# A change to a kernel

A Trainium2 kernel in Tile. Each change is traced through the code before it is run; then its result is given, and at the end why.

## The inputs

From the reference program:

~~~python
D_MODEL = 2048
BATCH = 1
SEQ = 512
DEPTH = 1
CONV_WIDTH = 3
CONV_GROUPS = 8
D_CONV = D_MODEL // 2
HGRN_HEADS = 8
HGRN_DK = 128
HGRN_DV = (D_MODEL // 2) // HGRN_HEADS
D_HGRN_K = HGRN_HEADS * HGRN_DK
D_HGRN_V = HGRN_HEADS * HGRN_DV
CHUNK = 64
D_FF = ((8 * D_MODEL // 3 + 255) // 256) * 256
N_MOD = 6
EPS = 1e-6
SPLITS = (D_CONV, D_CONV, D_CONV, D_HGRN_K, D_HGRN_K, D_HGRN_V, D_HGRN_V, D_MODEL, D_MODEL)
D_IN = sum(SPLITS)
kernel_name = "hybrid_conv_hgrn2_gated_merge_block"
_drawn_inputs = setup_inputs
def setup_inputs(seed: int = 0) -> dict:
    key = jax.random.key(seed)
    ks = jax.random.split(key, 20)
    def nrm(k, shape, fan_in):
        return jax.random.normal(k, shape, jnp.float32) * (fan_in ** -0.5)
    def gain(k, shape):
        return 1.0 + 0.02 * jax.random.normal(k, shape, jnp.float32)
    return {
        "x": jax.random.normal(ks[0], (BATCH, SEQ, D_MODEL), jnp.float32),
        "c": jax.random.normal(ks[1], (BATCH, D_MODEL), jnp.float32),
        "w_ada": nrm(ks[2], (DEPTH, D_MODEL, N_MOD * D_MODEL), D_MODEL) * 0.5,
        "b_ada": 0.02 * jax.random.normal(ks[3], (DEPTH, N_MOD * D_MODEL), jnp.float32),
        "norm_mix_g": gain(ks[4], (DEPTH, D_MODEL)),
        "w_in": nrm(ks[5], (DEPTH, D_MODEL, D_IN), D_MODEL),
        "conv_w": nrm(ks[6], (DEPTH, CONV_WIDTH, D_CONV), CONV_WIDTH),
        "lb_param": jax.random.normal(ks[7], (DEPTH + 1, D_HGRN_K), jnp.float32),
        "gnorm_g": gain(ks[8], (DEPTH, HGRN_DV)),
        "w_conv_out": nrm(ks[9], (DEPTH, D_CONV, D_MODEL), D_CONV),
        "w_hgrn_out": nrm(ks[10], (DEPTH, D_HGRN_V, D_MODEL), D_HGRN_V),
        "w_o": nrm(ks[11], (DEPTH, D_MODEL, D_MODEL), D_MODEL),
        "norm_ffn_g": gain(ks[12], (DEPTH, D_MODEL)),
        "w_ffn_gate": nrm(ks[13], (DEPTH, D_MODEL, D_FF), D_MODEL),
        "w_ffn_up": nrm(ks[14], (DEPTH, D_MODEL, D_FF), D_MODEL),
        "w_ffn_down": nrm(ks[15], (DEPTH, D_FF, D_MODEL), D_FF),
        "norm_final_g": gain(ks[16], (D_MODEL,)),
    }
def setup_inputs(seed=0):
    import zlib
    import numpy as np
    out = dict(_drawn_inputs(seed))
    spreads = {}
    factors = {'norm_mix_g': 7.437,
     'lb_param': 21.726,
     'gnorm_g': 200.0,
     'norm_ffn_g': 64.0,
     'norm_final_g': 24.111}
    for name, (base, spread) in spreads.items():
        noise = np.random.default_rng([zlib.crc32(name.encode()), seed]).standard_normal(out[name].shape)
        drawn = base * np.exp(spread * noise) if base else spread * noise
        out[name] = __import__('jax').numpy.asarray(drawn.astype(out[name].dtype))
    for name, factor in factors.items():
        out[name] = (out[name] * factor).astype(out[name].dtype)
    return out
~~~

## The kernel

This version passes the check below. Parts that the changes do not touch are left out, as marked.

~~~python
from contextlib import ExitStack
import concourse.bass as bass
import concourse.tile as tile
from concourse import mybir
from concourse._compat import with_exitstack
F32 = mybir.dt.float32
F32R = mybir.dt.float32r
U32 = mybir.dt.uint32
AF = mybir.ActivationFunctionType
ALU = mybir.AluOpType
P = 128
T = 512
D = 2048
KC = 16
EPS = 1e-6
LEVELS = (32, 16, 8, 4, 2, 1)
NLV = len(LEVELS) + 1
LOOK = 2
ULOOK = 2
MODS_RATE = 0.8
NS = 7
EARLY = 3
HCB = 5
COL_C = 0
COL_B = 16
COL_GM = 112
COL_GF = 128
COL_GL = 144
COL_GN = 160
COL_LB = 161
COL_CW = 177
NCOL = 201
GUARD_T = 2.0 ** -32
GUARD_A = 2.0 ** 64 - 2.0 ** 40
GUARD_C = -64.0 * 0.6931471805599453 / GUARD_A
@with_exitstack
def hybrid_block_kernel(ctx: ExitStack, tc: tile.TileContext, xt, cols, wam, war, wst, win, wco, who, wo, wg, wu, wd,
                        cf, out):
    nc = tc.nc
    cnt = [0]
    def nm(s):
        cnt[0] += 1
        return f"{s}{cnt[0]}"
    pp = ctx.enter_context(tc.tile_pool(name="persist", bufs=1, reuse_waits="tile"))
    xpool = ctx.enter_context(tc.tile_pool(name="xact", bufs=8, reuse_waits="tile"))
    s1 = ctx.enter_context(ExitStack())
    r1 = ctx.enter_context(ExitStack())
    cp = r1.enter_context(tc.tile_pool(name="const", bufs=1, side="right", reuse_waits="tile"))
    wmp = r1.enter_context(tc.tile_pool(name="wmod", bufs=2, side="right", reuse_waits="tile"))
    wp = s1.enter_context(tc.tile_pool(name="wts", bufs=3, reuse_waits="tile"))
    bpool = s1.enter_context(tc.tile_pool(name="actb", bufs=5, reuse_waits="tile"))
    opool = r1.enter_context(tc.tile_pool(name="acto", bufs=8, side="right", reuse_waits="tile"))
    hpool = s1.enter_context(tc.tile_pool(name="acth", bufs=16, reuse_waits="tile"))
    pools = {"x": xpool, "b": bpool, "o": opool, "h": hpool}
    def psum_pools(stack, *kinds):
        return [stack.enter_context(tc.tile_pool(name=f"{k}ps{nm('')}", bufs=n, space=bass.MemoryType.PSUM, reuse_waits="tile"))
                for k, n in kinds]
# ... lines 58 to 60 left out
    def act(dt=F32, shape=(P, 2, T), g="b"):
        return pools[g].tile(list(shape), dt, tag="act" + g, name=nm(g))
    def aux(shape=(P, T)):
        return psp["aux"].tile(list(shape), F32, tag="aux", name=nm("x"))
    def mmt(shape=(P, 2, T)):
        return psp["mm"].tile(list(shape), F32, tag="mm", name=nm("m"))
    V, S, G, TE = nc.vector, nc.scalar, nc.gpsimd, nc.tensor
    cfs = cp.tile([P, 640 + 64 * NLV], F32, name="cfs")
    ones = pp.tile([P, P], F32, name="ones")
    col = pp.tile([P, NCOL], F32, name="col")
# ... lines 71 to 76 left out
    csil = cp.tile([P, KC], F32, name="csil")
    modc = pp.tile([P, 96], F32, name="modc")
    lbc = cp.tile([P, 64], F32, name="lbc")
    smat = cp.tile([P, 2, 4, P], F32, name="smat")
    epsc = pp.tile([P, 1], F32, name="epsc")
    rt = pp.tile([P, T], F32, name="rt")
    accs = pp.tile([P, T], F32, name="accs")
    rowt = rt
    G.memset(epsc, EPS)
    def flat(t):
        return t.rearrange("p a b -> p (a b)")
    wlist = []
    wstate = {"dma": 0, "prep": 0, "use": 0, "raw": {}, "hl": {}}
    def w_dma():
        i = wstate["dma"]
        if i >= len(wlist):
            return
        raw = wp.tile([P, 1024], F32, tag="raw", name=nm("wr"))
        nw = wlist[i].shape[-1]
        nc.sync.dma_start(raw[:, 0:nw], wlist[i])
        wstate["raw"][i] = raw
        wstate["dma"] = i + 1
    def w_prep():
# ... lines 100 to 104 left out
        raw = wstate["raw"].pop(i)
        hi = wp.tile([P, 4, 256], F32R, tag="hi", name=nm("wh"))
        lo = wp.tile([P, 4, 256], F32R, tag="lo", name=nm("wl"))
# ... lines 108 to 112 left out
    def next_w(look=LOOK):
        i = wstate["use"]
        while wstate["prep"] <= min(i + look, len(wlist) - 1):
            w_prep()
        while wstate["dma"] <= min(i + look + 1, len(wlist) - 1):
            w_dma()
        wstate["use"] = i + 1
        return wstate["hl"].pop(i)
    background = []
    slow = {"gen": None, "rate": 0.0, "credit": 0.0}
    def slow_step(k=None):
        slow["credit"] += slow["rate"]
        while slow["gen"] is not None and (slow["credit"] >= 1.0 or k == "all"):
            slow["credit"] -= 1.0
            try:
                next(slow["gen"])
            except StopIteration:
                slow["gen"] = None
    def bg(n=1):
        slow_step()
        for _ in range(n):
            while background:
                try:
                    next(background[0])
                    break
                except StopIteration:
                    background.pop(0)
    def drain():
        while background:
            bg()
    def split(src, g="b"):
        hi, lo = act(F32R, g=g), act(F32R, g=g)
        S.copy(flat(hi), flat(src))
        V.tensor_tensor(flat(lo), flat(src), flat(hi).bitcast(F32), op=ALU.subtract)
        return hi, lo
    def kslice(pairs, kc):
        hi, lo = pairs[kc // 2]
        return hi[:, kc % 2, :], lo[:, kc % 2, :]
    ALL = slice(0, T)
    HALF = (slice(0, T // 2), slice(T // 2, T))
    def mm3(ps, w, kc, n, a, first, last, tok=ALL):
        hi, lo = w
        ah, al = a[0][:, tok], a[1][:, tok]
        wh = hi[:, kc, n * P:(n + 1) * P]
        wl = lo[:, kc, n * P:(n + 1) * P]
        TE.matmul(ps, wh, ah, start=first, stop=False)
        TE.matmul(ps, wh, al, start=False, stop=False)
        TE.matmul(ps, wl, ah, start=False, stop=last)
    def proj(pairs, nkq, k0=0, nbg=1):
        ps = mmt()
        for kq in range(nkq):
            w = next_w()
            for kc in range(4):
                a = kslice(pairs, k0 + kq * 4 + kc)
                for n in range(2):
                    mm3(ps[:, n, :], w, kc, n, a, kq == 0 and kc == 0, kq == nkq - 1 and kc == 3)
            bg(nbg)
        return ps
    def proj_tok(pairs, tok, hook):
        ps = mmt()
        for kq in range(4):
            w = next_w()
            for kc in range(4):
                a = kslice(pairs, kq * 4 + kc)
                for n in range(2):
                    mm3(ps[:, n, tok], w, kc, n, a, kq == 0 and kc == 0, kq == 3 and kc == 3, tok)
            hook()
        return ps
    def rstd(ps, n, t, tok=ALL):
        S.activation(t[:, tok], ps, AF.Sqrt, bias=epsc, scale=1.0 / n)
        V.reciprocal(t[:, tok], t[:, tok])
        return t
    def bc2(a):
        return a.unsqueeze(1).to_broadcast([P, 2, T])
    def winblk(j):
        return [win[j, kq] for kq in range(4)]
# ... lines 189 to 212 left out
        sq = act()
# ... lines 214 to 223 left out
    def mods_mm(n):
        aps = aux()
        for kq in range(4):
            wt = act(g="o")
            nc.sync.dma_start(flat(wt), wam[n, kq])
            wv = flat(wt).rearrange("p (k n) -> p k n", k=4)
            for k in range(4):
                TE.matmul(aps[32 * k:32 * k + 32, 0:256], c32v[:, kq * 4 + k, :], wv[:, k, :],
                          start=(kq == 0), stop=(kq == 3), skip_group_check=True)
        arow = smat[:, n % 2, 0:2, :].rearrange("p a b -> p (a b)")
        S.copy(arow, aps[:, 0:256])
        return arow
    def mods_h(n, arow):
# ... lines 237 to 239 left out
        scol = cp.tile([P, 6], F32, name=nm("scol"), tag="scol", bufs=3)
# ... lines 241 to 259 left out
        for i, ps in enumerate((pq, pf, pg)):
# ... lines 261 to 266 left out
    V.tensor_tensor(lt, col[:, COL_LB:COL_LB + 8], col[:, COL_LB + 8:COL_LB + 16], op=ALU.max)
    V.tensor_tensor(lbc[:, 8:16], col[:, COL_LB:COL_LB + 8], lt, op=ALU.subtract)
    V.tensor_tensor(lbc[:, 16:24], col[:, COL_LB + 8:COL_LB + 16], lt, op=ALU.subtract)
    S.activation(lbc[:, 8:24], lbc[:, 8:24], AF.Exp)
    V.tensor_tensor(lbc[:, 24:32], lbc[:, 8:16], lbc[:, 16:24], op=ALU.add)
# ... lines 272 to 276 left out
    def vproj():
        ps = mmt((P, 4, 256))
        for kq in range(4):
            hi, lo = next_w()
            for kc in range(4):
                ah, al = kslice(h, kq * 4 + kc)
                f, l = kq == 0 and kc == 0, kq == 3 and kc == 3
                for t in range(4):
                    ts_ = slice(t * P, (t + 1) * P)
                    TE.matmul(ps[:, t, :], ah[:, ts_], hi[:, kc, :], start=f and t % 2 == 0, stop=False, skip_group_check=True)
                    TE.matmul(ps[:, t, :], al[:, ts_], hi[:, kc, :], start=False, stop=False, skip_group_check=True)
                    TE.matmul(ps[:, t, :], ah[:, ts_], lo[:, kc, :], start=False, stop=l, skip_group_check=True)
            bg()
        return ps
    def evac_qfg(hp, pq, pf, pg):
        E = act(g="x")
        S.activation(flat(E), flat(pf), AF.Exp, scale=-1.0)
        q = act(g="x")
        S.activation(flat(q), flat(pq), AF.Silu)
        sg = act(g="x")
        S.activation(flat(sg), flat(pg), AF.Silu)
        return q, E, sg
    def evac_v(ps):
        v = act(F32, (P, 4, 256), g="x")
        S.copy(flat(v), flat(ps))
        return v
    o_t = []
    def core(hp, q, E, sg, v):
# ... lines 305 to 310 left out
        for e in range(2):
            hd = 2 * hp + e
            V.tensor_scalar(f[:, e, :], f[:, e, :], olb[:, hd:hd + 1], lbv[:, hd:hd + 1], op0=ALU.mult, op1=ALU.add)
        a = act()
        V.tensor_scalar(flat(a), flat(f), GUARD_T, GUARD_A, op0=ALU.is_lt, op1=ALU.mult)
        lf = act()
        V.scalar_tensor_tensor(flat(lf), flat(a), 1.0, flat(f), op0=ALU.add, op1=ALU.mult)
        S.activation(flat(lf), flat(lf), AF.Ln)
        V.scalar_tensor_tensor(flat(lf), flat(a), GUARD_C, flat(lf), op0=ALU.mult, op1=ALU.add)
# ... lines 320 to 322 left out
        L = act(g="x")
# ... lines 324 to 326 left out
        for li in range(0, NLV, 2):
            xs = []
            for lv in range(li, min(li + 2, NLV)):
                if lv == NLV - 1:
                    xs.append((k, q))
                    continue
                m = LEVELS[lv]
                nb = 1024 // (2 * m)
                X = act()
# ... lines 336 to 338 left out
                qv = flat(q).rearrange("p (b j) -> p b j", j=2 * m)
                ref = Lv[:, :, m - 1:m].to_broadcast([P, nb, m])
                V.tensor_tensor(Xv[:, :, 0:m], ref, Lv[:, :, 0:m], op=ALU.subtract)
                V.tensor_tensor(Xv[:, :, m:2 * m], Lv[:, :, m:2 * m], ref, op=ALU.subtract)
                S.activation(flat(X), flat(X), AF.Exp)
                V.tensor_tensor(Xv[:, :, 0:m], Xv[:, :, 0:m], kv[:, :, 0:m], op=ALU.mult)
                V.tensor_tensor(Xv[:, :, m:2 * m], Xv[:, :, m:2 * m], qv[:, :, m:2 * m], op=ALU.mult)
                xs.append((X, X))
                yield
            for e in range(2):
                sp = aux((P, 2, 4, 64))
                for i, (xa, xb) in enumerate(xs):
                    for c in range(8):
                        pr = 64 * (c % 2)
                        tt = slice(c * 64, c * 64 + 64)
                        TE.matmul(sp[pr:pr + 64, i, c // 2, :], xa[:, e, tt], xb[:, e, tt], start=True, stop=True,
                                  skip_group_check=True)
                for i in range(len(xs)):
                    for pr in (0, 64):
                        V.copy_predicated(smat[pr:pr + 64, e, :, pr:pr + 64],
                                          cms[pr:pr + 64, li + i, :].unsqueeze(1).to_broadcast([64, 4, 64]),
                                          sp[pr:pr + 64, i, :, :])
                yield
        EA = act(g="x")
        S.activation(flat(EA), flat(L), AF.Exp)
        EB = act(g="x")
        Lc = flat(L).rearrange("p (c j) -> p c j", j=64)
        EBc = flat(EB).rearrange("p (c j) -> p c j", j=64)
        V.tensor_tensor(EBc, Lc[:, :, 63:64].to_broadcast([P, 16, 64]), Lc, op=ALU.subtract)
        S.activation(flat(EB), flat(EB), AF.Exp)
        gl = cp.tile([P, 24], F32, name=nm("gl"), tag="gl", bufs=2)
# ... lines 370 to 374 left out
        V.tensor_tensor(flat(EA), flat(EA), flat(q), op=ALU.mult)
        V.tensor_tensor(flat(EB), flat(EB), flat(k), op=ALU.mult)
        yield
        for e in range(2):
            sp = aux((P, 4, 64))
            for c in range(4):
                TE.matmul(sp[0:64, c, :], EB[:, e, c * 128:c * 128 + 64], EA[:, e, c * 128 + 64:c * 128 + 128],
                          start=True, stop=True, skip_group_check=True)
            S.copy(smat[0:64, e, :, 64:128], sp[0:64, :, :])
        yield
        EBd = flat(EB).rearrange("p (c z j) -> p c z j", z=2, j=64)
        V.tensor_tensor(EAd[:, :, 1, :], EAd[:, :, 1, :], glv[:, :, 0:1].to_broadcast([P, 8, 64]), op=ALU.mult)
        V.tensor_tensor(EBd[:, :, 0, :], EBd[:, :, 0, :], glv[:, :, 1:2].to_broadcast([P, 8, 64]), op=ALU.mult)
        yield
        kT = act(F32, (P, 2, 3, P))
        st = act(F32, (P, 2, 3, P))
        for e in range(2):
            tp = aux((P, 3, P))
            for c in range(3):
                TE.transpose(tp[:, c, :], EB[:, e, c * P:(c + 1) * P], ident)
            S.copy(kT[:, e, :, :], tp)
        yield
        for e in range(2):
            kvp = aux((P, 3, P))
            for c in range(3):
                TE.matmul(kvp[:, c, :], kT[:, e, c, :], v[:, c, e * P:(e + 1) * P], start=True, stop=True)
            V.tensor_copy(st[:, e, 0, :], kvp[:, 0, :])
            for c in (1, 2):
# ... lines 403 to 406 left out
        for e in range(2):
            op = aux((P, 4, P))
            for c in range(4):
                TE.matmul(op[:, c, :], v[:, c, e * P:(e + 1) * P], smat[:, e, c, :], start=True, stop=(c == 0))
                if c:
                    TE.matmul(op[:, c, :], st[:, e, c - 1, :], EA[:, e, c * P:(c + 1) * P], start=False, stop=True)
            V.tensor_copy(ot[:, e, :], op.rearrange("p c j -> p (c j)"))
            yield
        sq = act(g="x")
        S.activation(flat(sq), flat(ot), AF.Square)
        rr = act()
        for e in range(2):
            mp = aux()
            TE.matmul(mp, ones, sq[:, e, :], start=True, stop=True)
            r = rstd(mp, P, rr[:, e, :])
            V.scalar_tensor_tensor(ot[:, e, :], ot[:, e, :], col[:, COL_GN:COL_GN + 1], r, op0=ALU.mult, op1=ALU.mult)
            yield
        V.tensor_tensor(flat(ot), flat(ot), flat(sg), op=ALU.mult)
        o_t[hp] = split(ot, "o")
        yield
    u_dram = [nc.dram_tensor(f"u_scratch_{j}", (P, 2, T), F32).ap() for j in range(4)]
    def conv(j):
        ps = proj(h, 4)
        ac = act()
        S.copy(flat(ac), flat(ps))
        ps = proj(h, 4)
        V.tensor_tensor(flat(ac), flat(ac), flat(ps), op=ALU.mult)
        y = act()
        for e in range(2):
            cw = [col[:, COL_CW + 8 * t + 2 * j + e:COL_CW + 8 * t + 2 * j + e + 1] for t in range(3)]
            V.tensor_scalar(y[:, e, :], ac[:, e, :], cw[2], None, op0=ALU.mult)
            for t in (1, 0):
                d = 2 - t
                V.scalar_tensor_tensor(y[:, e, d:T], ac[:, e, 0:T - d], cw[t], y[:, e, d:T], op0=ALU.mult, op1=ALU.add)
        ps = proj(h, 4)
        V.tensor_tensor(flat(y), flat(y), flat(ps), op=ALU.mult)
        nc.sync.dma_start(u_dram[j], y)
    def mods():
        for md in range(4):
            for b in range(4):
                acc = act(F32, (P, T))
                for s in range(8):
                    wt = wmp.tile([P, 2, T], F32, tag="wm", name=nm("wm"))
                    nc.sync.dma_start(flat(wt), war[md * 4 + b, s])
                    for z in range(2):
                        kc = 2 * s + z
                        sc = csil[:, kc:kc + 1]
                        if kc == 0:
                            V.tensor_scalar(acc, wt[:, z, :], sc, None, op0=ALU.mult)
                        else:
                            V.scalar_tensor_tensor(acc, wt[:, z, :], sc, acc, op0=ALU.mult, op1=ALU.add)
                    yield
                rp = aux()
                TE.matmul(rp[32 * b:32 * b + 32, :], ones[:, 0:32], acc, start=True, stop=True)
                S.copy(rowt[32 * b:32 * b + 32, :], rp[32 * b:32 * b + 32, :])
            tp = aux((P, 4, P))
            for j in range(4):
                TE.transpose(tp[:, j, :], rowt[:, j * P:(j + 1) * P], ident)
            c0 = 32 + 16 * md
            V.tensor_tensor(modc[:, c0:c0 + 16].rearrange("p (b j) -> p b j", j=4),
                            tp.rearrange("p j (b r) -> p b j r", r=32)[:, :, :, 0],
                            col[:, COL_B + c0:COL_B + c0 + 16].rearrange("p (b j) -> p b j", j=4), op=ALU.add)
        V.tensor_scalar(modc[:, 64:80], modc[:, 64:80], 1.0, None, op0=ALU.add)
        V.tensor_tensor(modc[:, 64:80], modc[:, 64:80], col[:, COL_GF:COL_GF + 16], op=ALU.mult)
    slow["gen"] = mods()
    slow["rate"] = MODS_RATE
    for hp in range(4):
        o_t.append(None)
        if hp:
            pq = proj(h, 4)
# ... lines 477 to 480 left out
        drain()
        background.append(core(hp, *qeg, v))
        conv(hp)
    m_t = []
    for j in range(8):
        ps = proj(h, 4, nbg=2)
        m = act(g="x")
        S.activation(flat(m), flat(ps), AF.Sigmoid)
        m_t.append(m)
    for j in range(8):
        ps = proj(o_t, 2)
        V.tensor_tensor(flat(m_t[j]), flat(m_t[j]), flat(ps), op=ALU.mult)
    u = []
    for j in range(4):
        y = act()
        nc.sync.dma_start(y, u_dram[j])
        u.append(split(y, "o"))
    mg = [None] * 8
    for j in range(8):
        ps = proj(h, 4)
# ... lines 501 to 505 left out
        ps = proj(u, 2)
        V.tensor_tensor(flat(sa), flat(sa), flat(ps), op=ALU.mult)
        V.tensor_tensor(flat(m_t[j]), flat(m_t[j]), flat(sa), op=ALU.add)
        if j == 7:
            mg[j] = split(m_t[j], "h")
    def evac_x1(j, ps, gcol, tok, stats, sqa):
        xp = x1[j]
        for e in range(2):
            n = gcol + 2 * j + e
            V.scalar_tensor_tensor(xp[:, e, tok], ps[:, e, tok], modc[:, n:n + 1], xp[:, e, tok], op0=ALU.mult, op1=ALU.add)
        if not stats:
            return None
        sq = sqa()
        S.activation(sq[:, :, tok], xp[:, :, tok], AF.Square)
        if j == 0:
            V.tensor_tensor(accs[:, tok], sq[:, 0, tok], sq[:, 1, tok], op=ALU.add)
        elif j < 7:
            for e in range(2):
                V.tensor_tensor(accs[:, tok], accs[:, tok], sq[:, e, tok], op=ALU.add)
        return sq
    def stats_begin(m, tok):
        TE.matmul(m, ones, accs[:, tok], start=True, stop=False)
        return m
    def stats_fin(m, sq, tok):
        for n in range(2):
            TE.matmul(m, ones, sq[:, n, tok], start=False, stop=(n == 1))
        return rstd(m, D, rt, tok)
    slow_step("all")
    r1.close()
    H = T // 2
    r2 = ctx.enter_context(ExitStack())
    wr2 = r2.enter_context(tc.tile_pool(name="wraw2", bufs=3, side="right", reuse_waits="tile"))
    r3 = ctx.enter_context(ExitStack())
    sap = r3.enter_context(tc.tile_pool(name="sacta", bufs=16, side="right", reuse_waits="tile"))
    ulist = []
    def upass(t, hpair, kinds):
        ulist.extend((t[hpair, kq], u, kinds[2 * kq + u]) for kq in range(4) for u in range(2))
    CLK = "C" * 8
    STK = "S" * NS + "C" * (8 - NS)
# ... lines 545 to 548 left out
    for i, (t, p) in enumerate(passes[EARLY:]):
        upass(t, p, STK)
        if t is wg and p % 2 == 0 and p:
            ulist.extend((wd[j, p // 2 - 1], u, "D") for j in range(8) for u in range(2))
    ulist.extend((wd[j, 10], u, "D" if 2 * j + u < 3 else "T") for j in range(8) for u in range(2))
    us = {"dma": 0, "prep": 0, "use": 0, "raw": {}, "hl": {}, "pool": None, "after": ()}
    def u_dma():
        i = us["dma"]
        src = ulist[i][0]
        raw = wr2.tile([P, 2, 4, P], F32, tag="raw", name=nm("ur"))
        nc.sync.dma_start(raw, src.rearrange("p (u b n) -> p u b n", u=2, b=4))
        us["raw"][i] = us["raw"][i + 1] = raw
        us["dma"] = i + 2
    sa = [[sap.tile([P, 2, H], F32R, tag="sa", name=nm("sa")) for _ in range(2)] for _ in range(8)]
    sb = []
    pend = []
    def pstep():
        while pend:
            try:
                next(pend[0])
                return
            except StopIteration:
                pend.pop(0)
    def pdrain():
        while pend:
            pstep()
    def a21(j):
        k = 2 * (NS - 1 - j)
        t = sb[NS - 1 - k // 8][k // 4 % 2]
        return t[:, 1 + k % 4, :], t[:, 2 + k % 4, :]
    def aop(j, e, half):
        if half == 0:
            t, i = sa[j], e
        elif j >= NS:
            t, i = sb[j], e
        elif e == 0:
            return a21(j)
        else:
            t, i = sb[j], 0
        return t[0][:, i, :], t[1][:, i, :]
    def h2_direct(j, half, temp):
        tok = HALF[half]
        y = temp()
        V.tensor_tensor(y[:, :, tok], x1[j][:, :, tok], rt[:, tok].unsqueeze(1).to_broadcast([P, 2, H]), op=ALU.mult)
        for e in range(2):
            n = 2 * j + e
            if j % 2:
                V.tensor_scalar(y[:, e, tok], y[:, e, tok], modc[:, 64 + n:65 + n], modc[:, 48 + n:49 + n],
                                op0=ALU.mult, op1=ALU.add)
            else:
                S.activation(y[:, e, tok], y[:, e, tok], AF.Identity, bias=modc[:, 48 + n:49 + n],
                             scale=modc[:, 64 + n:65 + n])
        if half == 0 or j >= NS:
            hi, lo = (sa if half == 0 else sb)[j]
            S.copy(hi, y[:, :, tok])
            V.tensor_tensor(lo, y[:, :, tok], hi.bitcast(F32), op=ALU.subtract)
        else:
            for e in range(2):
                hi, lo = aop(j, e, 1)
                S.copy(hi, y[:, e, tok])
                V.tensor_tensor(lo, y[:, e, tok], hi.bitcast(F32), op=ALU.subtract)
    def stats_a(sq):
        yield
        stats_fin(stats_begin(aux()[:, HALF[0]], HALF[0]), sq, HALF[0])
        for j in range(8):
            h2_direct(j, 0, act)
            yield
    x1 = []
    for j in range(8):
        xp = act(g="x")
        nc.sync.dma_start(xp, xt[j])
        x1.append(xp)
        if j < 6:
            evac_x1(j, proj(mg, 4), 32, ALL, True, act)
    for i, tok in enumerate(HALF):
        for j in (6, 7):
            ps = proj_tok(mg, tok, pstep)
            if j == 7 and i == 1:
                break
            sq = evac_x1(j, ps, 32, tok, True, act)
        if i == 0:
            pend.append(stats_a(sq))
            for _ in range(3):
                u_dma()
    psB = ps
    pdrain()
    s1.close()
    s2 = ctx.enter_context(ExitStack())
    wp2 = s2.enter_context(tc.tile_pool(name="wts2", bufs=3, reuse_waits="tile"))
    hcp = s2.enter_context(tc.tile_pool(name="hc", bufs=HCB, reuse_waits="tile"))
    tmp = s2.enter_context(tc.tile_pool(name="evt", bufs=2, reuse_waits="tile"))
    s2s = s2.enter_context(ExitStack())
    sbp = s2s.enter_context(tc.tile_pool(name="sactb", bufs=2 * NS, reuse_waits="tile"))
    clp = s2s.enter_context(tc.tile_pool(name="sactc", bufs=2 * (8 - NS), reuse_waits="tile")) if NS < 8 else None
    for j in range(8):
        sb.append([sbp.tile([P, 5, H], F32R, tag="sb", name=nm("sb")) if j < NS else
                   clp.tile([P, 2, H], F32R, tag="sc", name=nm("sc")) for _ in range(2)])
    def hc(dt=F32, shape=(P, 2, T)):
        return hcp.tile(list(shape), dt, tag="hc", name=nm("hc"))
    def u_prep():
        i = us["prep"]
        while us["dma"] <= i:
            u_dma()
        _, u, kind = ulist[i]
        raw = us["raw"].pop(i)[:, u, :, :]
        pool = us["pool"] if kind == "T" else wp2
        shp = [P, 4, P] if kind == "T" else [P, 7, P]
        hi = pool.tile(shp, F32R, tag="hi", name=nm("uh"))
        lo = pool.tile(shp, F32R, tag="lo", name=nm("ul"))
        if kind == "S":
            S.copy(hi[:, 0:3, :], raw[:, 1:4, :])
            sm = wp2.tile([P, 4, P], F32, tag="sm", name=nm("us"), bufs=2)
            V.tensor_tensor(sm[:, 0:2, :], raw[:, 1:3, :], raw[:, 0:1, :].to_broadcast([P, 2, P]), op=ALU.subtract)
            V.tensor_tensor(sm[:, 2, :], sm[:, 1, :], raw[:, 1, :], op=ALU.add)
            V.tensor_tensor(sm[:, 3, :], raw[:, 3, :], sm[:, 2, :], op=ALU.subtract)
            S.copy(hi[:, 3:7, :], sm)
            V.tensor_tensor(lo[:, 0:3, :], raw[:, 1:4, :], hi[:, 0:3, :].bitcast(F32), op=ALU.subtract)
            V.tensor_tensor(lo[:, 3:7, :], sm, hi[:, 3:7, :].bitcast(F32), op=ALU.subtract)
        else:
            with ExitStack() as order:
                for ins in us["after"]:
                    order.enter_context(tc.issue_after(ins.ins))
                S.copy(hi[:, 0:4, :], raw)
                V.tensor_tensor(lo[:, 0:4, :], raw, hi[:, 0:4, :].bitcast(F32), op=ALU.subtract)
        us["hl"][i] = (hi, lo)
        us["prep"] = i + 1
    def next_u():
        i = us["use"]
        for k in range(i, min(i + ULOOK + 1, len(ulist))):
            if ulist[k][2] == "T" and us["pool"] is None:
                break
            if us["prep"] <= k:
                u_prep()
        while us["dma"] <= min(i + ULOOK + 3, len(ulist) - 2):
            u_dma()
        us["use"] = i + 1
        return us["hl"].pop(i)
    def m3(ps, wh, wl, ah, al, first, last):
        TE.matmul(ps, wh, ah, start=first, stop=False, skip_group_check=True)
        TE.matmul(ps, wh, al, start=False, stop=False, skip_group_check=True)
        TE.matmul(ps, wl, ah, start=False, stop=last, skip_group_check=True)
    def h2_sums(j):
        y = hc(F32, (P, 4, H))
        hi, lo = aop(j, 0, 1)
        V.tensor_tensor(y[:, 0:2, :], sa[j][0].bitcast(F32), sa[j][1].bitcast(F32), op=ALU.add)
        V.tensor_tensor(y[:, 2, :], sb[j][0][:, 0, :].bitcast(F32), sb[j][1][:, 0, :].bitcast(F32), op=ALU.add)
        V.tensor_tensor(y[:, 3, :], hi.bitcast(F32), lo.bitcast(F32), op=ALU.add)
        yield
        sf = hc(F32, (P, 4, H))
        V.scalar_tensor_tensor(sf[:, 0, :], y[:, 3, :], -1.0, y[:, 2, :], op0=ALU.mult, op1=ALU.subtract)
        V.scalar_tensor_tensor(sf[:, 1, :], sf[:, 0, :], -1.0, y[:, 0, :], op0=ALU.mult, op1=ALU.subtract)
        V.tensor_tensor(sf[:, 2, :], y[:, 0, :], y[:, 3, :], op=ALU.subtract)
        V.tensor_tensor(sf[:, 3, :], y[:, 1, :], sf[:, 1, :], op=ALU.subtract)
        yield
        S.copy(sb[j][0][:, 1:5, :], sf)
        V.tensor_tensor(sb[j][1][:, 1:5, :], sf, sb[j][0][:, 1:5, :].bitcast(F32), op=ALU.subtract)
    def cl_unit(w, j, half, o0, o1, first, last):
        hi, lo = w
        for e in range(2):
            ah, al = aop(j, e, half)
            for o, b in ((o0, 1 + 2 * e), (o1, 2 * e)):
                m3(o, hi[:, b, :], lo[:, b, :], ah, al, first and e == 0, last and e == 1)
    def cl_pass(half):
        ps = mmt()
        for j in range(8):
            w = next_u()
            cl_unit(w, j, half, ps[:, 0, HALF[half]], ps[:, 1, HALF[half]], j == 0, j == 7)
            pstep()
        return ps
    PROD = ((0, 0, 0), (1, 1, 2), (2, 4, 5), (3, 5, 4), (4, 2, 6), (5, 3, 3), (6, 6, 1))
    def st_pass():
        ps = psp["st"].tile([P, 8, H], F32, tag="st", name=nm("st"))
        for j in range(8):
            w = next_u()
            if j < NS:
                hi, lo = w
                for o, a_, b_ in PROD:
                    t, i = (sa[j], a_) if a_ < 2 else (sb[j], a_ - 2)
                    m3(ps[:, o, :], hi[:, b_, :], lo[:, b_, :], t[0][:, i, :], t[1][:, i, :],
                       j == 0 and o % 2 == 0, j == 7)
            else:
                cl_unit(w, j, 0, ps[:, 1, :], ps[:, 6, :], False, j == 7)
                cl_unit(w, j, 1, ps[:, 4, :], ps[:, 7, :], False, j == 7)
            pstep()
        pdrain()
        return ps
    def st_evac(ps, c):
        m1 = tmp.tile([P, H], F32, tag="m1", name=nm("e"))
        u3 = tmp.tile([P, H], F32, tag="u3", name=nm("e"))
        S.copy(m1, ps[:, 0, :])
        V.tensor_tensor(c[:, :, 0:H], ps[:, 1:3, :], m1.unsqueeze(1).to_broadcast([P, 2, H]), op=ALU.add)
        yield
        V.tensor_tensor(u3, ps[:, 3, :], c[:, 1, 0:H], op=ALU.add)
        V.tensor_tensor(c[:, 1, 0:H], ps[:, 5, :], c[:, 1, 0:H], op=ALU.add)
        yield
        V.tensor_tensor(c[:, :, H:T], ps[:, 4:6, :], u3.unsqueeze(1).to_broadcast([P, 2, H]), op=ALU.add)
        yield
        V.tensor_tensor(c[:, 1, 0:H], ps[:, 6, :], c[:, 1, 0:H], op=ALU.add)
        if NS < 8:
            V.tensor_tensor(c[:, 1, H:T], ps[:, 7, :], c[:, 1, H:T], op=ALU.add)
        yield
    hid = {}
    def gate_evac(p, ps, c):
        yield from st_evac(ps, c)
        S.activation(flat(c), flat(c), AF.Silu)
        yield
    def up_evac(p, ps, cg):
        c = hc()
        yield from st_evac(ps, c)
        V.tensor_tensor(flat(c), flat(c), flat(cg), op=ALU.mult)
        yield
        yield from hid_split(p, c)
    def up_last(p, ps, cg):
        c = hc()
        hi, lo = hc(F32R), hc(F32R)
        hid[p] = (hi, lo)
        def fin(tok):
            V.tensor_tensor(c[:, :, tok], c[:, :, tok], cg[:, :, tok], op=ALU.mult)
            return (S.copy(hi[:, :, tok], c[:, :, tok]),
                    V.tensor_tensor(lo[:, :, tok], c[:, :, tok], hi[:, :, tok].bitcast(F32), op=ALU.subtract))
        m1 = tmp.tile([P, H], F32, tag="m1", name=nm("e"))
        u3 = tmp.tile([P, H], F32, tag="u3", name=nm("e"))
        S.copy(m1, ps[:, 0, :])
        V.tensor_tensor(c[:, :, 0:H], ps[:, 1:3, :], m1.unsqueeze(1).to_broadcast([P, 2, H]), op=ALU.add)
        V.tensor_tensor(u3, ps[:, 3, :], c[:, 1, 0:H], op=ALU.add)
        V.tensor_tensor(c[:, 1, 0:H], ps[:, 5, :], c[:, 1, 0:H], op=ALU.add)
        V.tensor_tensor(c[:, 1, 0:H], ps[:, 6, :], c[:, 1, 0:H], op=ALU.add)
        us["after"] = fin(HALF[0])
        V.tensor_tensor(c[:, :, H:T], ps[:, 4:6, :], u3.unsqueeze(1).to_broadcast([P, 2, H]), op=ALU.add)
        if NS < 8:
            V.tensor_tensor(c[:, 1, H:T], ps[:, 7, :], c[:, 1, H:T], op=ALU.add)
        fin(HALF[1])
        yield
    def hid_split(p, c):
        hi, lo = hc(F32R), hc(F32R)
        S.copy(flat(hi), flat(c))
        yield
        V.tensor_tensor(flat(lo), flat(c), flat(hi).bitcast(F32), op=ALU.subtract)
        hid[p] = (hi, lo)
        yield
    def down(hd, ps):
        for u in range(2):
            hi, lo = next_u()
            hv = hi.rearrange("p a b -> p (a b)")[:, 0:512].rearrange("p (k n) -> p k n", k=2)
            lv = lo.rearrange("p a b -> p (a b)")[:, 0:512].rearrange("p (k n) -> p k n", k=2)
            for k in range(2):
                for n in range(2):
                    ns = slice(n * P, (n + 1) * P)
                    m3(ps[:, n, :], hv[:, k, ns], lv[:, k, ns], hd[u][0][:, k, :], hd[u][1][:, k, :],
                       u == 0 and k == 0, u == 1 and k == 1)
            pstep()
    def ev_x1(j, ps):
        evac_x1(j, ps, 80, ALL, False, None)
        yield
    def stats_b():
        sqB = evac_x1(7, psB, 32, HALF[1], True, hc)
        stats_fin(stats_begin(aux()[:, HALF[1]], HALF[1]), sqB, HALF[1])
        yield
        for j in range(8):
            h2_direct(j, 1, hc)
            yield
            yield
    def sums(js):
        for j in js:
            yield from h2_sums(j)
            yield
    pend.append(stats_b())
    cgs = {}
    for half in range(2):
        tok = HALF[half]
        for t, p in passes[:EARLY]:
            ps = cl_pass(half)
            if t is wg:
                if half == 0:
                    cgs[p] = hc()
                S.activation(cgs[p][:, :, tok], ps[:, :, tok], AF.Silu)
            else:
                V.tensor_tensor(cgs[p][:, :, tok], cgs[p][:, :, tok], ps[:, :, tok], op=ALU.mult)
                if half == 1:
                    pend.append(hid_split(p, cgs.pop(p)))
        pdrain()
        if half == 0:
            pend.append(sums(range(NS - 2)))
    pend.append(sums(range(NS - 2, NS)))
    ps1.close()
    ps2 = ctx.enter_context(ExitStack())
    psp["st"] = ps2.enter_context(tc.tile_pool(name="stps", bufs=2, space=bass.MemoryType.PSUM, reuse_waits="tile"))
    for t, p in passes[EARLY:]:
        ps = st_pass()
        if t is wg:
            cgs[p] = hc()
            pend.append(gate_evac(p, ps, cgs[p]))
        else:
            pend.append((up_last if p == 21 else up_evac)(p, ps, cgs.pop(p)))
        if t is wg and p % 2 == 0 and p:
            hd = [hid.pop(p - 2), hid.pop(p - 1)]
            for j in range(8):
                if j % 2 == 0:
                    dps = psp["st"].tile([P, 4, T], F32, tag="st", name=nm("st"))
                pj = dps[:, 2 * (j % 2):2 * (j % 2) + 2, :]
                down(hd, pj)
                pend.append(ev_x1(j, pj))
            pdrain()
    pdrain()
    hd = [hid.pop(20), hid.pop(21)]
    s2s.close()
    r3.close()
    us["pool"] = ctx.enter_context(tc.tile_pool(name="tailw", bufs=16, reuse_waits="tile"))
    obp = ctx.enter_context(tc.tile_pool(name="tailo", bufs=3, reuse_waits="tile"))
    def sq_t():
        return obp.tile([P, 2, T], F32, tag="sq", name=nm("sq"))
    def out_half(j):
        return obp.tile([P, 2, H], F32, tag="ob", name=nm("ob"), bufs=16)
    ws = []
    def tail_w(j, u):
        while len(ws) <= 2 * j + u:
            ws.append(next_u())
        return ws[2 * j + u]
    def tail_mm(ps, j, u, tok):
        hi, lo = tail_w(j, u)
        hv = hi[:, 0:4, :].rearrange("p a b -> p (a b)").rearrange("p (k n) -> p k n", k=2)
        lv = lo[:, 0:4, :].rearrange("p a b -> p (a b)").rearrange("p (k n) -> p k n", k=2)
        for k in range(2):
            for n in range(2):
                ns = slice(n * P, (n + 1) * P)
                m3(ps[:, n, tok], hv[:, k, ns], lv[:, k, ns], hd[u][0][:, k, tok], hd[u][1][:, k, tok],
                   u == 0 and k == 0, u == 1 and k == 1)
    st = psp["st"].tile([P, 4, T], F32, tag="st", name=nm("st"))
    for u in range(2):
        for j in range(2):
            tail_mm(st[:, 2 * j:2 * j + 2, :], j, u, HALF[0])
    ps2.close()
    psp["aux"], psp["mm"] = psum_pools(ctx, ("aux", 2), ("mm", 3))
    for tok in HALF:
        outs = []
        for j in range(8):
            if tok is HALF[0] and j < 2:
                ps = st[:, 2 * j:2 * j + 2, :]
            else:
                ps = mmt()
                for u in range(2):
                    tail_mm(ps, j, u, tok)
            if j == 7:
                m = stats_begin(aux()[:, tok], tok)
            sq = evac_x1(j, ps, 80, tok, True, sq_t)
            ob = out_half(j)
            outs.append(ob)
            for e in range(2):
                n = 2 * j + e
                S.activation(ob[:, e, :], x1[j][:, e, tok], AF.Copy, scale=col[:, COL_GL + n:COL_GL + n + 1])
        stats_fin(m, sq, tok)
        for j in range(8):
            V.tensor_tensor(outs[j], outs[j], rt[:, tok].unsqueeze(1).to_broadcast([P, 2, H]), op=ALU.mult)
            nc.sync.dma_start(out[j][:, :, tok], outs[j])
def _layout(inputs):
    import numpy as np
    def colm(v):
        return np.asarray(v).reshape(-1, P).T
    def wtile(w, n=256, k=4):
        K, N = w.shape
        r = w.reshape(K // (P * k), k, P, N // n, n).transpose(3, 0, 2, 1, 4)
        return np.ascontiguousarray(r).reshape(N // n, K // (P * k), P, k * n)
    g = {k: np.asarray(v) for k, v in inputs.items()}
    x = g["x"][0]
    a = {}
    a["xt"] = np.ascontiguousarray(x.T.reshape(8, 2, P, T).transpose(0, 2, 1, 3))
    a["cols"] = np.ascontiguousarray(np.concatenate(
        [colm(g["c"]), colm(g["b_ada"][0]), colm(g["norm_mix_g"][0]), colm(g["norm_ffn_g"][0]),
         colm(g["norm_final_g"]), colm(g["gnorm_g"][0]), colm(g["lb_param"][0]), colm(g["lb_param"][1]),
         colm(g["conv_w"][0])], axis=1))
    wa = g["w_ada"][0]
    sc = wa[:, D:2 * D].reshape(D, KC, P)
    sh = wa[:, 0:D].reshape(D, KC, P)
    a["wam"] = wtile(np.concatenate([sc, sh], axis=2).reshape(D, 2 * D))
    a["war"] = wtile(wa[:, 2 * D:], n=T, k=2)
    wi = g["w_in"][0].reshape(KC, P, 44, 256)
    a["wst"] = np.ascontiguousarray(wi[:, :, [12, 16, 24]]).reshape(KC, P, 768)
    a["win"] = wtile(g["w_in"][0])
    a["wco"] = wtile(g["w_conv_out"][0])
    a["who"] = wtile(g["w_hgrn_out"][0])
    a["wo"] = wtile(g["w_o"][0])
    for nm_, w in (("wg", g["w_ffn_gate"][0]), ("wu", g["w_ffn_up"][0])):
        r = w.reshape(4, 2, 2, P, 22, 2, P)
        q = np.empty((22, 4, P, 2, 4, P), np.float32)
        for b, (e, n) in enumerate(((0, 1), (0, 0), (1, 1), (1, 0))):
            q[:, :, :, :, b, :] = r[:, :, e, :, :, n, :].transpose(3, 0, 2, 1, 4)
        a[nm_] = q.reshape(22, 4, P, 1024)
    a["wd"] = wtile(g["w_ffn_down"][0])
    cf = np.zeros((P, 768 + 64 * NLV), np.float32)
    cf[:, 0:128] = 1.0
    cf[:, 128:256] = np.eye(P)
    cf[:, 256:768] = (np.arange(T) % 64 != 0).astype(np.float32)[None]
    s = (np.arange(P) % 64)[:, None]
    t = np.arange(64)[None]
    for i, m in enumerate(LEVELS):
        cf[:, 768 + 64 * i:832 + 64 * i] = (s // (2 * m) == t // (2 * m)) & (s % (2 * m) < m) & (t % (2 * m) >= m)
    cf[:, 768 + 64 * (NLV - 1):] = s == t
    a["cf"] = cf
    return a
def kernel(**inputs):
    import numpy as _np
    import concourse.bacc as _bacc
    import concourse.tile as _tile
    from concourse import mybir as _mybir
    from concourse.bass_utils import run_bass_kernel_spmd as _run
    nc = _bacc.Bacc("TRN2", target_bir_lowering=False, num_devices=1)
    arrays, args = {}, []
    for name, a in _layout(inputs).items():
        a = _np.ascontiguousarray(a)
        arrays[f"in_{name}_dram"] = a
        args.append(nc.dram_tensor(f"in_{name}_dram", a.shape, _mybir.dt.from_np(a.dtype), kind="ExternalInput").ap())
    args.append(nc.dram_tensor("out_0_dram", (8, P, 2, T), F32, kind="ExternalOutput").ap())
    with _tile.TileContext(nc) as tc:
        hybrid_block_kernel(tc, *args)
    r = _run(nc, [arrays], core_ids=[0])
# ... lines 964 to 966 left out
~~~

## The check

Each version is built for the chip and then run in the instruction-level simulator with its race detector on. The run must end, and the outputs must be finite and agree with the reference within bounds. A version can fail by a data race, a semaphore race, a deadlock, NaN or inf, wrong values, a read of memory that it has not written, or a refusal by the build. The simulator fills memory that was never written with NaN and refuses most reads of bytes that still belong to an earlier tile. Tile gives a tile its slot at its first write; tiles of one tag take their slots in the order in which the code first writes them, while other ready work may be reordered; a deadlock over slots is found when the kernel is built.

## Change 1, to the kernel above

~~~diff
--- before.py
+++ after.py
@@ -666,7 +666,7 @@
             V.tensor_tensor(lo[:, 3:7, :], sm, hi[:, 3:7, :].bitcast(F32), op=ALU.subtract)
         else:
             with ExitStack() as order:
-                for ins in us["after"]:
+                for ins in us["after"] if i >= len(ulist) - 12 else ():
                     order.enter_context(tc.issue_after(ins.ins))
                 S.copy(hi[:, 0:4, :], raw)
                 V.tensor_tensor(lo[:, 0:4, :], raw, hi[:, 0:4, :].bitcast(F32), op=ALU.subtract)
@@ -686,7 +686,7 @@
     def m3(ps, wh, wl, ah, al, first, last):
         TE.matmul(ps, wh, ah, start=first, stop=False, skip_group_check=True)
         TE.matmul(ps, wh, al, start=False, stop=False, skip_group_check=True)
-        TE.matmul(ps, wl, ah, start=False, stop=last, skip_group_check=True)
+        return TE.matmul(ps, wl, ah, start=False, stop=last, skip_group_check=True)
     def h2_sums(j):
         y = hc(F32, (P, 4, H))
         hi, lo = aop(j, 0, 1)
@@ -758,27 +758,6 @@
         V.tensor_tensor(flat(c), flat(c), flat(cg), op=ALU.mult)
         yield
         yield from hid_split(p, c)
-    def up_last(p, ps, cg):
-        c = hc()
-        hi, lo = hc(F32R), hc(F32R)
-        hid[p] = (hi, lo)
-        def fin(tok):
-            V.tensor_tensor(c[:, :, tok], c[:, :, tok], cg[:, :, tok], op=ALU.mult)
-            return (S.copy(hi[:, :, tok], c[:, :, tok]),
-                    V.tensor_tensor(lo[:, :, tok], c[:, :, tok], hi[:, :, tok].bitcast(F32), op=ALU.subtract))
-        m1 = tmp.tile([P, H], F32, tag="m1", name=nm("e"))
-        u3 = tmp.tile([P, H], F32, tag="u3", name=nm("e"))
-        S.copy(m1, ps[:, 0, :])
-        V.tensor_tensor(c[:, :, 0:H], ps[:, 1:3, :], m1.unsqueeze(1).to_broadcast([P, 2, H]), op=ALU.add)
-        V.tensor_tensor(u3, ps[:, 3, :], c[:, 1, 0:H], op=ALU.add)
-        V.tensor_tensor(c[:, 1, 0:H], ps[:, 5, :], c[:, 1, 0:H], op=ALU.add)
-        V.tensor_tensor(c[:, 1, 0:H], ps[:, 6, :], c[:, 1, 0:H], op=ALU.add)
-        us["after"] = fin(HALF[0])
-        V.tensor_tensor(c[:, :, H:T], ps[:, 4:6, :], u3.unsqueeze(1).to_broadcast([P, 2, H]), op=ALU.add)
-        if NS < 8:
-            V.tensor_tensor(c[:, 1, H:T], ps[:, 7, :], c[:, 1, H:T], op=ALU.add)
-        fin(HALF[1])
-        yield
     def hid_split(p, c):
         hi, lo = hc(F32R), hc(F32R)
         S.copy(flat(hi), flat(c))
@@ -839,7 +818,8 @@
             cgs[p] = hc()
             pend.append(gate_evac(p, ps, cgs[p]))
         else:
-            pend.append((up_last if p == 21 else up_evac)(p, ps, cgs.pop(p)))
+            if p < 21:
+                pend.append(up_evac(p, ps, cgs.pop(p)))
         if t is wg and p % 2 == 0 and p:
             hd = [hid.pop(p - 2), hid.pop(p - 1)]
             for j in range(8):
@@ -849,16 +829,39 @@
                 down(hd, pj)
                 pend.append(ev_x1(j, pj))
             pdrain()
-    pdrain()
-    hd = [hid.pop(20), hid.pop(21)]
     s2s.close()
     r3.close()
     us["pool"] = ctx.enter_context(tc.tile_pool(name="tailw", bufs=16, reuse_waits="tile"))
     obp = ctx.enter_context(tc.tile_pool(name="tailo", bufs=3, reuse_waits="tile"))
+    def up_last(p, ps, cg):
+        c = hc()
+        hi, lo = hc(F32R), obp.tile([P, 2, T], F32R, tag="lo", name=nm("lo"), bufs=1)
+        hid[p] = (hi, lo)
+        def fin(tok):
+            V.tensor_tensor(c[:, :, tok], c[:, :, tok], cg[:, :, tok], op=ALU.mult)
+            return (S.copy(hi[:, :, tok], c[:, :, tok]),
+                    V.tensor_tensor(lo[:, :, tok], c[:, :, tok], hi[:, :, tok].bitcast(F32), op=ALU.subtract))
+        m1 = tmp.tile([P, H], F32, tag="m1", name=nm("e"))
+        u3 = tmp.tile([P, H], F32, tag="u3", name=nm("e"))
+        S.copy(m1, ps[:, 0, :])
+        V.tensor_tensor(c[:, :, 0:H], ps[:, 1:3, :], m1.unsqueeze(1).to_broadcast([P, 2, H]), op=ALU.add)
+        V.tensor_tensor(u3, ps[:, 3, :], c[:, 1, 0:H], op=ALU.add)
+        V.tensor_tensor(c[:, 1, 0:H], ps[:, 5, :], c[:, 1, 0:H], op=ALU.add)
+        V.tensor_tensor(c[:, 1, 0:H], ps[:, 6, :], c[:, 1, 0:H], op=ALU.add)
+        us["after"] = fin(HALF[0])
+        with ExitStack() as order:
+            for ins in us["after"]:
+                order.enter_context(tc.issue_after(ins.ins))
+            V.tensor_tensor(c[:, :, H:T], ps[:, 4:6, :], u3.unsqueeze(1).to_broadcast([P, 2, H]), op=ALU.add)
+            if NS < 8:
+                V.tensor_tensor(c[:, 1, H:T], ps[:, 7, :], c[:, 1, H:T], op=ALU.add)
+            fin(HALF[1])
+    up_last(21, ps, cgs.pop(21))
+    hd = [hid.pop(20), hid.pop(21)]
     def sq_t():
         return obp.tile([P, 2, T], F32, tag="sq", name=nm("sq"))
     def out_half(j):
-        return obp.tile([P, 2, H], F32, tag="ob", name=nm("ob"), bufs=16)
+        return obp.tile([P, 2, H], F32, tag="ob", name=nm("ob"), bufs=14)
     ws = []
     def tail_w(j, u):
         while len(ws) <= 2 * j + u:
@@ -871,14 +874,21 @@
         for k in range(2):
             for n in range(2):
                 ns = slice(n * P, (n + 1) * P)
-                m3(ps[:, n, tok], hv[:, k, ns], lv[:, k, ns], hd[u][0][:, k, tok], hd[u][1][:, k, tok],
-                   u == 0 and k == 0, u == 1 and k == 1)
+                ins = m3(ps[:, n, tok], hv[:, k, ns], lv[:, k, ns], hd[u][0][:, k, tok], hd[u][1][:, k, tok],
+                         u == 0 and k == 0, u == 1 and k == 1)
+        return ins
     st = psp["st"].tile([P, 4, T], F32, tag="st", name=nm("st"))
     for u in range(2):
         for j in range(2):
             tail_mm(st[:, 2 * j:2 * j + 2, :], j, u, HALF[0])
     ps2.close()
     psp["aux"], psp["mm"] = psum_pools(ctx, ("aux", 2), ("mm", 3))
+    def emit_out(m, sq, outs, tok):
+        stats_fin(m, sq, tok)
+        for j in range(8):
+            V.tensor_tensor(outs[j], outs[j], rt[:, tok].unsqueeze(1).to_broadcast([P, 2, H]), op=ALU.mult)
+            nc.sync.dma_start(out[j][:, :, tok], outs[j])
+    done = None
     for tok in HALF:
         outs = []
         for j in range(8):
@@ -887,7 +897,10 @@
             else:
                 ps = mmt()
                 for u in range(2):
-                    tail_mm(ps, j, u, tok)
+                    ins = tail_mm(ps, j, u, tok)
+            if j == 0 and done is not None:
+                with tc.issue_after(ins.ins):
+                    emit_out(*done)
             if j == 7:
                 m = stats_begin(aux()[:, tok], tok)
             sq = evac_x1(j, ps, 80, tok, True, sq_t)
@@ -896,10 +909,8 @@
             for e in range(2):
                 n = 2 * j + e
                 S.activation(ob[:, e, :], x1[j][:, e, tok], AF.Copy, scale=col[:, COL_GL + n:COL_GL + n + 1])
-        stats_fin(m, sq, tok)
-        for j in range(8):
-            V.tensor_tensor(outs[j], outs[j], rt[:, tok].unsqueeze(1).to_broadcast([P, 2, H]), op=ALU.mult)
-            nc.sync.dma_start(out[j][:, :, tok], outs[j])
+        done = (m, sq, outs, tok)
+    emit_out(*done)
 def _layout(inputs):
     import numpy as np
     def colm(v):
~~~

### Trace

1. The diff, in its order.
- `u_prep`: the `us["after"]` edges now apply only for `i >= len(ulist) - 12`.
- `m3` returns its last matmul.
- `up_last` leaves its place. It was a generator in `pend`; it becomes a plain function called after `s2s.close()` and `r3.close()`.
- The last `wu` pass appends nothing to `pend`, and one `pdrain()` goes.
- New `up_last`: `lo` comes from `obp`, tag "lo", bufs=1. The second half is traced under `issue_after`.
- `ob` bufs goes from 16 to 14.
- `tail_mm` returns `ins`.
- `emit_out` for half 0 is deferred to j == 0 of half 1, under `issue_after(ins.ins)`. Half 1's runs at the end.

2. Does the removed `pdrain()` strand work? Each `st_pass` ends with `pdrain()`. The queue uses `p == 21` as its end, and the line building `passes` is left out. The pops `hid.pop(p - 2), hid.pop(p - 1)` and the final pair 20, 21 fit an order wg p, wu p. With that order, gate_evac(21) is appended after pass (wg,21) and drained inside pass (wu,21). up_evac(20) is drained inside pass (wg,21). After the loop `pend` is empty, `ps` is the (wu,21) tile and `cgs[21]` and `hid[20]` exist. `up_last(21, ps, cgs.pop(21))` then sets `hid[21]` before `hid.pop(21)`. The body has no `yield`, so the call really emits its instructions.

3. Does `up_last` read a closed pool? It uses `hc` (hcp), `tmp`, `ps` from "st", and `obp`. The pools hcp and tmp belong to s2, which stays open. "st" belongs to ps2, closed later than the call. s2s held only sbp and clp, and r3 only sap; their last readers are the `st_pass` matmuls and earlier sums, all traced before. Nothing in `up_last` touches `sa` or `sb`.

4. Slots of "hc", HCB=5. Live at entry: hi and lo of 20, and cg 21, three tiles. `c` makes four and `hi` five. The old code's `lo` made six, which looks like more than the pool. There the second-half multiply that last reads cg did not depend on `lo`, so it could be scheduled before `lo` took its slot. The new code orders the second half after the first-half `lo` subtract, which would close a cycle if `lo` still needed cg's slot. Is that the trap? `lo` is `obp.tile(..., tag="lo", bufs=1)`, a slot of its own, so five tiles fit five slots and the subtract waits for no hc slot.

5. Edges inside `up_last`: the Vector add at `c[:, :, H:T]`, the `ps[:, 7, :]` add, the multiply and the second subtract follow the first subtract; `S.copy` of half 1 follows `S.copy` of half 0. The first-half instructions read ps, m1, c, cg and hi only. No path returns, so no cycle.

6. Space in tailo per partition. Before: sq 3×4096 = 12288, ob 16×2048 = 32768, total 45056. After: sq 12288, ob 14×2048 = 28672, lo 1×4096, total 45056. Equal, so the placement is unchanged.

7. Weight units, N = len(ulist). The last 16 are N-16..N-1; the first three are "D". The last unit of the last Strassen pass, N-17, preps up to N-15. In the tail, the first `next_u` (i = N-16) preps N-14 into wp2, whose third slot frees when unit N-17's matmuls end. N-13 onward is "T" with `us["pool"]` already set. Only N-12 onward gets the order edges; N-14 and N-13 are merely less restricted, and their data ordering does not rest on those edges. `us["after"]` is set before any of N-12..N-1 is prepared, and `fin(HALF[0])` needs none of those weights. There are 13 T tiles for 16 slots.

8. PSUM. "st" is two slots of 8 KiB, four banks each. The last pass tile stays in one while `st` takes the other, freed by gate_evac(21). Each `st[:, 2*j+n, :]` is its own bank, so the interleaved groups j=0 and j=1 clear different zero regions, which the Trainium skill's PSUM page gives as whole banks per quadrant. After `ps2.close()`, the aux and mm banks (2 + 6) wait on readers: `up_last` for ps, and evac j=0,1 for `st`. Those readers need no mm tile.

9. Deferred `emit_out`. On the first trip, tok0, `done` is None. At j == 7, `m` starts in an aux bank with `start=True, stop=False`, and `done = (m, sq, outs, tok)` saves all four. On the half-1 trip at j == 0 the else branch runs, since `tok is HALF[0]` is false, so `ins` is a fresh matmul with k=1, n=1, u=1. Then `emit_out(*done)` adds two matmuls to `m`. The matmuls between write mm banks, so do their start flags clear `m`'s bits? No: aux and mm are separate tiles in separate banks. The second `stats_begin` at j == 7 takes the second aux slot.

10. "sq" with bufs=3: sq of j=7, tok0, is read by stats_fin in `emit_out`, which is traced before evac_x1 of half 1, j=0. Its release does not depend on later sq tiles. The edge makes stats_fin follow half-1 j=0 matmuls; those need an mm slot freed by an evac of tok0 (tiles j=2..7 are six, this is the seventh, so j=4's slot), already traceable without stats_fin.

11. "ob" with 14 slots for 16 tiles: half 0 takes eight, half 1 j=0..5 takes six more. j=6 needs a slot freed by the store of outs[0], j=7 one more. Is a store traced before? Yes, at j == 0. Its chain is stats_fin, rt, multiply, DMA, none reading half-1 ob tiles. Had it remained unissued until the end, a slot cycle would exist; it is not. Store completion is what releases the slot, and Tile generates that wait.

12. Values across the deferral. `rt[:, tok]` and `accs[:, tok]` use disjoint column halves, so half 1's sums do not alter half 0's. `outs` is a new list per half. `ob` was computed from x1 of tok0 before, and `evac_x1` of half 1 writes only the tok1 columns. `emit_out(*done)` after the loop covers half 1. All sixteen half-stores are present.

13. Legality: `lo` is F32R written by Vector and read as a moving operand, shape [P,2,T], indexed `[:, k, tok]`. `op.ins` is the same attribute taken from Scalar and Vector calls; the matmul call's return value is the only new use, and the Trainium skill does not say what it returns. A builder that returned nothing would refuse it, which seems unlikely.

14. Weighing: the riskiest new access is the early write of `lo` under the half-1 ordering edges, closed by `obp.tile([P, 2, T], F32R, tag="lo", ..., bufs=1)`. Next is the 14-slot ob ring, closed by `emit_out(*done)` at j == 0. No fault was found; a pass is the forecast, with leftover doubt about the matmul return and the unseen `passes` line.

Verdict before the run: it passes the check (chance of passing: 90 in 100).

### Result

The version passed the check.

## Why change 1 passed

A near version deadlocked:

~~~text
DeadlockException: Deadlock detected!
Tile ur3353_25808 (needed by I-25809, InstDMACopy from kernel.py::559) is waiting for a slot of tag 'raw' of pool 'wraw2' (bufs=3); all of that tag's slots are held by ur3325_25641, ur3336_25715, ur3341_25749.
Tile hc3328_25669 (needed by I-25679, InstTensorTensor from kernel.py::768) is waiting for a slot of tag 'hc' of pool 'hc' (bufs=5); all of that tag's slots are held by hc3288_25343, hc3289_25344, hc3297_25414, hc3326_25667, hc3327_25668.
If the tiles on a line above must be live at the same time, raise bufs= for their tag or give some of them another tag.
  line 972, in kernel: with _tile.TileContext(nc) as tc:
~~~

From that version to this one (the hunks that bear on the fault; one other is left out):

~~~diff
--- before.py
+++ after.py
@@ -759,28 +759,4 @@
         yield
         yield from hid_split(p, c)
-    def up_last(p, ps, cg):
-        c = hc()
-        hi, lo = hc(F32R), hc(F32R)
-        hid[p] = (hi, lo)
-        def fin(tok):
-            V.tensor_tensor(c[:, :, tok], c[:, :, tok], cg[:, :, tok], op=ALU.mult)
-            return (S.copy(hi[:, :, tok], c[:, :, tok]),
-                    V.tensor_tensor(lo[:, :, tok], c[:, :, tok], hi[:, :, tok].bitcast(F32), op=ALU.subtract))
-        m1 = tmp.tile([P, H], F32, tag="m1", name=nm("e"))
-        u3 = tmp.tile([P, H], F32, tag="u3", name=nm("e"))
-        S.copy(m1, ps[:, 0, :])
-        V.tensor_tensor(c[:, :, 0:H], ps[:, 1:3, :], m1.unsqueeze(1).to_broadcast([P, 2, H]), op=ALU.add)
-        V.tensor_tensor(u3, ps[:, 3, :], c[:, 1, 0:H], op=ALU.add)
-        V.tensor_tensor(c[:, 1, 0:H], ps[:, 5, :], c[:, 1, 0:H], op=ALU.add)
-        V.tensor_tensor(c[:, 1, 0:H], ps[:, 6, :], c[:, 1, 0:H], op=ALU.add)
-        us["after"] = fin(HALF[0])
-        with ExitStack() as order:
-            for ins in us["after"]:
-                order.enter_context(tc.issue_after(ins.ins))
-            V.tensor_tensor(c[:, :, H:T], ps[:, 4:6, :], u3.unsqueeze(1).to_broadcast([P, 2, H]), op=ALU.add)
-            if NS < 8:
-                V.tensor_tensor(c[:, 1, H:T], ps[:, 7, :], c[:, 1, H:T], op=ALU.add)
-            fin(HALF[1])
-        yield
     def hid_split(p, c):
         hi, lo = hc(F32R), hc(F32R)
@@ -853,14 +830,37 @@
                 pend.append(ev_x1(j, pj))
             pdrain()
-    pdrain()
-    hd = [hid.pop(20), hid.pop(21)]
     s2s.close()
     r3.close()
     us["pool"] = ctx.enter_context(tc.tile_pool(name="tailw", bufs=16, reuse_waits="tile"))
     obp = ctx.enter_context(tc.tile_pool(name="tailo", bufs=3, reuse_waits="tile"))
+    def up_last(p, ps, cg):
+        c = hc()
+        hi, lo = hc(F32R), obp.tile([P, 2, T], F32R, tag="lo", name=nm("lo"), bufs=1)
+        hid[p] = (hi, lo)
+        def fin(tok):
+            V.tensor_tensor(c[:, :, tok], c[:, :, tok], cg[:, :, tok], op=ALU.mult)
+            return (S.copy(hi[:, :, tok], c[:, :, tok]),
+                    V.tensor_tensor(lo[:, :, tok], c[:, :, tok], hi[:, :, tok].bitcast(F32), op=ALU.subtract))
+        m1 = tmp.tile([P, H], F32, tag="m1", name=nm("e"))
+        u3 = tmp.tile([P, H], F32, tag="u3", name=nm("e"))
+        S.copy(m1, ps[:, 0, :])
+        V.tensor_tensor(c[:, :, 0:H], ps[:, 1:3, :], m1.unsqueeze(1).to_broadcast([P, 2, H]), op=ALU.add)
+        V.tensor_tensor(u3, ps[:, 3, :], c[:, 1, 0:H], op=ALU.add)
+        V.tensor_tensor(c[:, 1, 0:H], ps[:, 5, :], c[:, 1, 0:H], op=ALU.add)
+        V.tensor_tensor(c[:, 1, 0:H], ps[:, 6, :], c[:, 1, 0:H], op=ALU.add)
+        us["after"] = fin(HALF[0])
+        with ExitStack() as order:
+            for ins in us["after"]:
+                order.enter_context(tc.issue_after(ins.ins))
+            V.tensor_tensor(c[:, :, H:T], ps[:, 4:6, :], u3.unsqueeze(1).to_broadcast([P, 2, H]), op=ALU.add)
+            if NS < 8:
+                V.tensor_tensor(c[:, 1, H:T], ps[:, 7, :], c[:, 1, H:T], op=ALU.add)
+            fin(HALF[1])
+    up_last(21, ps, cgs.pop(21))
+    hd = [hid.pop(20), hid.pop(21)]
     def sq_t():
         return obp.tile([P, 2, T], F32, tag="sq", name=nm("sq"))
     def out_half(j):
-        return obp.tile([P, 2, H], F32, tag="ob", name=nm("ob"), bufs=16)
+        return obp.tile([P, 2, H], F32, tag="ob", name=nm("ob"), bufs=14)
     ws = []
     def tail_w(j, u):
~~~

The tightest place is the "hc" ring (`HCB = 5`). When `up_last` reaches the first-half subtract, hi and lo of 20, cg of 21, `c` and `hi` are live: five tiles. What keeps it right is `obp.tile([P, 2, T], F32R, tag="lo", name=nm("lo"), bufs=1)`.

The near version had `hi, lo = hc(F32R), hc(F32R)` under the same `issue_after` block. Its message lists five held tiles, with hc3328 as the sixth, needed by I-25679, a tensor_tensor. By order of creation that is `lo`, and line 768, counted from the hunk header, is the subtract in `fin`, first run by `fin(HALF[0])`. cg's slot frees only after the half-1 multiply, which the edges hold behind that subtract; the other four tiles are needed later too. That closes the cycle. The 'raw' line is likely a consequence: weight splits ordered after the same subtract keep their raw tiles.

The kernel before the change also made six hc tiles. It was protected because its half-1 multiply carried no edge, so cg could be released before `lo` took a slot. The rule comes from the message and the code: an ordering edge must not put a slot's last reader behind an instruction waiting for a slot of that tag when no other slot of the tag can come free first. The 4096 bytes of `lo` are paid for by two fewer ob slots of 2048.

On a chip. No chip run of this version is shown, and a pass in the simulator leaves that open.

The trace in hindsight. The forecast was right, and step 4 decided it: it named the cycle that the near run shows. Step 10 is false: "the seventh, so j=4's slot". With three mm slots, tiles j=2..7 being one to six, the seventh reuses the fourth tile's slot, that of j=5; its evacuation also precedes `emit_out`, so the conclusion stands. Step 11's "a slot cycle would exist" is a guess, not run: ready stores might be scheduled earlier. Step 2 rested on the left-out `passes` line, and step 13 on a guess about the matmul's return. The pass settles that `.ins` works on it, and that the 14-slot ring and the deferred output build.

To carry over. When an ordering edge is added to code drawing on a full slot ring, list the live tiles at the edge's source and check that the slots of the tag it waits for are not all released only by instructions behind the edge. A tile moved to another pool breaks such a cycle if that pool has a free slot and the bytes fit.
